# A change to a kernel

A Trainium2 kernel in Tile for eight cores. Each change is traced through the code before it is run; then its result is given, and at the end why.

## The inputs

From the reference program:

~~~python
D_MODEL = 1024
BATCH = 1
SEQ = 512
DEPTH = 1
DEC_BATCH = 1
DEC_SEQ = 1024
PAST_LEN = 128
HEAD_DIM = 64
N_Q_HEADS = 8
N_KV_HEADS = 2
GROUP = N_Q_HEADS // N_KV_HEADS
ATTN_W = N_Q_HEADS * HEAD_DIM
KV_W = N_KV_HEADS * HEAD_DIM
POOL_WINDOWS = (2, 4, 8, 16)
POOL_CH = 128
POOL_W = POOL_CH * len(POOL_WINDOWS)
MIX_W = ATTN_W + POOL_W
IN_W = ATTN_W + 2 * KV_W + POOL_W
D_FF = 4 * D_MODEL
PLE_DIM = 256
GRID_W = 64
ROPE_THETA = 10000.0
ROPE_PAIRS = HEAD_DIM // 4
Q_BLOCK = 128
EPS = 1e-6
kernel_name = "hybrid_gqa_pool_encoder"
_drawn_inputs = setup_float32
def setup_float32(seed: int = 0) -> dict:
    key = jax.random.key(0)
    ks = jax.random.split(key, 20)
    f32 = jnp.float32
    def nrm(k, shape, scale):
        return jax.random.normal(k, shape, f32) * scale
    def gain(k, shape):
        return 1.0 + 0.05 * jax.random.normal(k, shape, f32)
    return {
        "x_prompt": nrm(ks[0], (BATCH, SEQ, D_MODEL), 1.0),
        "x_sample": nrm(ks[1], (DEC_BATCH, DEC_SEQ, D_MODEL), 1.0),
        "p_prompt": nrm(ks[2], (DEPTH, BATCH, SEQ, PLE_DIM), 1.0),
        "p_sample": nrm(ks[3], (DEPTH, DEC_BATCH, DEC_SEQ, PLE_DIM), 1.0),
        "norm_mix_g": gain(ks[4], (DEPTH, D_MODEL)),
        "w_in": nrm(ks[5], (DEPTH, D_MODEL, IN_W), D_MODEL ** -0.5),
        "q_norm_g": gain(ks[6], (DEPTH, HEAD_DIM)),
        "k_norm_g": gain(ks[7], (DEPTH, HEAD_DIM)),
        "w_pool": nrm(ks[8], (DEPTH, len(POOL_WINDOWS), POOL_CH, POOL_CH), POOL_CH ** -0.5),
        "pool_scale": gain(ks[9], (DEPTH, POOL_W)),
        "w_out": nrm(ks[10], (DEPTH, MIX_W, D_MODEL), MIX_W ** -0.5),
        "norm_mlp_g": gain(ks[11], (DEPTH, D_MODEL)),
        "w_up": nrm(ks[12], (DEPTH, D_MODEL, D_FF), D_MODEL ** -0.5),
        "w_down": nrm(ks[13], (DEPTH, D_FF, D_MODEL), D_FF ** -0.5),
        "norm_ple_g": gain(ks[14], (DEPTH, D_MODEL)),
        "w_ple_gate": nrm(ks[15], (DEPTH, D_MODEL, D_MODEL), D_MODEL ** -0.5),
        "w_ple_proj": nrm(ks[16], (DEPTH, PLE_DIM, D_MODEL), PLE_DIM ** -0.5),
        "final_norm_g": gain(ks[17], (D_MODEL,)),
    }
def setup_float32(seed=0):
    import zlib
    import numpy as np
    out = dict(_drawn_inputs(seed))
    spreads = {}
    factors = {'q_norm_g': 8.0, 'k_norm_g': 8.0, 'norm_ple_g': 24.969}
    for name, (base, spread) in spreads.items():
        noise = np.random.default_rng([zlib.crc32(name.encode()), seed]).standard_normal(out[name].shape)
        drawn = base * np.exp(spread * noise) if base else spread * noise
        out[name] = __import__('jax').numpy.asarray(drawn.astype(out[name].dtype))
    for name, factor in factors.items():
        out[name] = (out[name] * factor).astype(out[name].dtype)
    return out
def setup_inputs():
    return {k: jnp.asarray(v).astype(jnp.bfloat16) for k, v in setup_float32(0).items()}
~~~

## The kernel

This version passes the check below. Parts that the changes do not touch are left out, as marked.

~~~python
import ml_dtypes
import numpy as np
import concourse.bass as bass
from concourse import mybir
from concourse.libnrt import PhysicalAddress, get_dma_mask_from_physical, logical_to_physical_core_id
BF = mybir.dt.bfloat16
HF = mybir.dt.float16
F32 = mybir.dt.float32
ACT = mybir.ActivationFunctionType
ALU = mybir.AluOpType
AX = mybir.AxisListType
SHARD = ("core_a", "core_b", "hbm")
GROUPS = [list(range(8))]
EPS = 1e-6
# ... lines 15 to 19 left out
def _routes(arm):
    node = arm.node_id_4 & 1
    first = arm.logical - arm.logical % 8
    phys = [logical_to_physical_core_id(first + r, node, trn_type="TRN2") for r in range(8)]
# ... lines 24 to 26 left out
    for r in sorted(range(8), key=lambda r: bin(masks[r]).count("1")):
# ... lines 28 to 31 left out
        pa = PhysicalAddress.from_phys(phys[r])
        out[r] = (pa.rid, pa.pnc, m)
    return arm.logical % 8, out
def _root_routes(arm):
    node = arm.node_id_4 & 1
    first = arm.logical - arm.logical % 8
    me, root = (logical_to_physical_core_id(c, node, trn_type="TRN2") for c in (arm.logical, first))
# ... lines 39 to 43 left out
def _rope_table(T):
    t = np.arange(T)
# ... lines 46 to 48 left out
    C = np.concatenate([np.cos(ar), np.cos(ar), np.cos(ac), np.cos(ac)], 1)
    S = np.concatenate([-np.sin(ar), np.sin(ar), -np.sin(ac), np.sin(ac)], 1)
    return np.stack([C / 8, S / 8, C, S], 1).astype(np.float32)
def _pool_bands():
    B = np.zeros((8, 224, 4, 192), np.float32)
    for r in range(8):
# ... lines 55 to 61 left out
        for g in range(4):
            h = 1 << g
            for rows, base, n, T, o in ((srow, 128 * r, 128, 1024, 0), (prow, 64 * r, 64, 512, 128)):
                for i in range(n):
                    t = base + i
                    lo, hi = max(t - h, 0), min(t + h, T)
                    for s in range(lo, hi):
                        B[r, rows[s], g, o + i] += 1.0 / (hi - lo)
                    B[r, rows[t], g, o + i] -= 1.0
    return B.astype(np.float16)
def kernel(tc, ins, outs):
# ... lines 73 to 77 left out
    idh_d = nc.inline_tensor(eye.astype(np.float16), name="ident_h")
    id4_d = nc.inline_tensor(np.tile(eye[:, None, :], (1, 4, 1)).astype(ml_dtypes.bfloat16), name="ident4")
    half = np.tile(eye[:, 0:64] + eye[:, 64:128], (1, 2))
    half_d = nc.inline_tensor(half, name="half_id")
    bm = np.zeros((4, 4, 128), np.float16)
    for j in range(4):
        bm[j, j] = 1.0 / 16
    bm_d = nc.inline_tensor(bm, name="bmask")
    def manual_dep(later, earlier, why):
        tc.add_manual_dep(
            later.ins,
            earlier.ins.name,
            mybir.DependencyInfo(mybir.DependencyClass.Sync, mybir.DependencyReason.DATA),
            reason=why,
        )
    x_s = ins["x_sample"][0]
    x_p = ins["x_prompt"][0]
    from contextlib import ExitStack
    with ExitStack() as top:
        cst = top.enter_context(tc.tile_pool(name="cst", bufs=1))
        wbig = top.enter_context(tc.tile_pool(name="wbig", bufs=1))
        psA = top.enter_context(tc.tile_pool(name="psA", bufs=2, space=bass.MemoryType.PSUM))
        psB = top.enter_context(tc.tile_pool(name="psB", bufs=4, space=bass.MemoryType.PSUM))
        def tA():
            return psA.tile([128, 1024], F32, name="A", tag="A")
        def tB(shape, dt=F32):
# ... lines 104 to 109 stand in the diff
        gmlp = cst.tile([128, 8], BF, name="gmlp")
        gple = cst.tile([128, 8], BF, name="gple")
        gqk = pa.tile([128, 4, 64], BF, name="gqk")
        with nc.allow_non_contiguous_dma(reason="gains"):
            nc.scalar.dma_start(gmix[:], ins["norm_mix_g"][0].rearrange("(k p) -> p k", p=128))
        for i, nm in enumerate(("q_norm_g", "k_norm_g")):
            nc.scalar.dma_start(gqk[:, 2 * i, :], ins[nm][0:1, :].broadcast_to([128, 64]))
        pid = nc.sync.partition_id()
        xS = cst.tile([128, 1024], BF, name="xS")
        nc.sync.dma_start(xS[:], x_s[bass.ds(pid * 128, 128), :])
        xA = pa.tile([96, 1024], BF, name="xA")
        nc.sync.dma_start(xA[0:64, :], x_p[bass.ds(pid * 64, 64), :])
        gp = nc.gpsimd.partition_id()
        nc.gpsimd.dma_start(xA[64:72, :], x_s[bass.ds((gp * 128 + 128) % 1024, 8), :])
        nc.gpsimd.dma_start(xA[72:80, :], x_s[bass.ds((gp * 128 + 1016) % 1024, 8), :])
        nc.gpsimd.dma_start(xA[80:88, :], x_p[bass.ds((gp * 64 + 64) % 512, 8), :])
        nc.gpsimd.dma_start(xA[88:96, :], x_p[bass.ds((gp * 64 + 504) % 512, 8), :])
        win = wbig.tile([128, 8, 1280], BF, name="win", tag="win")
        win_r = ins["w_in"][0].rearrange("(k p) n -> p k n", p=128)
        nc.sync.dma_start(win[:, :, 512:768], win_r[:, :, 512:768])
        rope_s = pa.tile([128, 4, 64], F32, name="rope_s")
        rope_p = pa.tile([64, 4, 64], F32, name="rope_p")
        nc.sync.dma_start(rope_s[:], rope_s_d[bass.ds(pid * 128, 128)])
        nc.sync.dma_start(rope_p[:], rope_p_d[bass.ds(pid * 64, 64)])
        nc.sync.dma_start(win[:, :, 0:512], win_r[:, :, 0:512])
        nc.sync.dma_start(win[:, :, 768:1280], win_r[:, :, 768:1280])
        bS = pa.tile([128, 4, 192], HF, name="bS")
        bA = pa.tile([96, 4, 192], HF, name="bA")
        band_r = band_d[bass.ds(pid, 1)].rearrange("a p g t -> (a p) g t")
        nc.sync.dma_start(bS[:], band_r[0:128])
        nc.sync.dma_start(bA[:], band_r[128:224])
        wpool = pa.tile([128, 4, 128], BF, name="wpool")
        nc.sync.dma_start(wpool[:], ins["w_pool"][0].rearrange("g c d -> c g d"))
        pS = pa.tile([128, 256], BF, name="pS")
        pP = pa.tile([64, 256], BF, name="pP")
        nc.sync.dma_start(pS[:], ins["p_sample"][0, 0])
        nc.sync.dma_start(pP[:], ins["p_prompt"][0, 0])
        wpl = pa.tile([128, 2, 1024], BF, name="wpl")
        nc.sync.dma_start(wpl[:], ins["w_ple_proj"][0].rearrange("(k p) n -> p k n", p=128))
        ident4 = cst.tile([128, 4, 128], BF, name="ident4")
        nc.sync.dma_start(ident4[:], id4_d[:, :, :])
        ident = ident4[:, 0, :]
        bmask = cst.tile([68, 4, 128], HF, name="bmask")
        nc.sync.dma_start(bmask[64:68], bm_d[:, :, :])
        half_id = cst.tile([128, 128], F32, name="half_id")
        nc.sync.dma_start(half_id[:], half_d[:, :])
        pscale = cst.tile([128, 4], BF, name="pscale")
        with nc.allow_non_contiguous_dma(reason="gains"):
            nc.sync.dma_start(pscale[:], ins["pool_scale"][0].rearrange("(k p) -> p k", p=128))
            nc.sync.dma_start(gmlp[:], ins["norm_mlp_g"][0].rearrange("(k p) -> p k", p=128))
            nc.sync.dma_start(gple[:], ins["norm_ple_g"][0].rearrange("(k p) -> p k", p=128))
        xP = cst.tile([128, 512], BF, name="xP")
        for c in range(2):
# ... lines 163 to 183 stand in the diff
        nc.scalar.activation(junk[:, 0:512], xS[:, 0:512], ACT.Square, accum_out=ss1[:, 0:1])
        nc.vector.scalar_tensor_tensor(
# ... lines 186 to 199 stand in the diff
                nc.gpsimd.tensor_copy(gv[:, w, 1, :, c, :], gv[:, w, 0, :, 1 - c, :])
        cs = {}
# ... lines 202 to 212 stand in the diff
                    tp[:, 4 * c : 4 * c + 4, 0:n],
# ... lines 214 to 221 stand in the diff
        vp = pa.tile([64, 2, 65], BF, name="vp")
        nc.gpsimd.memset(vl[:, :, 64:65], 1.0)
# ... lines 224 to 281 stand in the diff
                pieces = [(vl, vS[:, me], cc.sems[1]), (vp, vP[me % 2 * 64 : me % 2 * 64 + 64, me // 2], cc.sems[1])]
                for src, dst, sem in [(kTl, kTall[0:64, me], cc.sems[0])] + pieces:
                    cc.remote_dma_fused(
                        [
                            bass.RemoteDMATransfer(
                                dma_engine_mask=m,
                                srcs=[bass.Src(src[:])],
                                dsts=[bass.Dst(dst, rid=rid, pnc=pnc, write_sem=sem.sem)],
                            )
                            for rid, pnc, m in routes
                        ]
                    )
            cc.wait_inc(cc.sems[0], 16, acquire=[kTall[:]], expected_ns=8000)
            cc.wait_inc(cc.sems[1], 32, acquire=[vS[:], vP[:]], expected_ns=8000)
        wout = wbig.tile([128, 8, 1024], BF, name="wout", tag="wo")
        d = nc.sync.dma_start(wout[:], ins["w_out"][0].rearrange("(k p) n -> p k n", p=128))
        manual_dep(d, last_kv, "exchange first")
        up_r = ins["w_up"][0].rearrange("(k p) n -> p k n", p=128)
        dn_r = ins["w_down"][0].rearrange("(k p) n -> p k n", p=128)
        wup, wdn = [], [None] * 4
        for j in range(4):
# ... lines 303 to 335 stand in the diff
                nc.tensor.transpose(tp[:, h, :], qn["s"][:, 4 * g + h, :], ident_h[:])
            nc.scalar.copy(qS[0:64, g, :], tp[:].rearrange("p h t -> p (h t)"))
        tp = tB([64, 8, 64], HF)
        for h in range(8):
            nc.tensor.transpose(tp[:, h, :], qn["p"][:, h, :], ident_h[0:64, 0:64])
        nc.scalar.copy(qP[0:64, :], tp[:].rearrange("p h t -> p (h t)"))
        dT = pa.tile([128, 4, 192], HF, name="dT")
        for gg in range(2):
            dps = tB([128, 2, 192])
            for g in range(2):
                c0 = (2 * gg + g) * 128
# ... lines 347 to 368 stand in the diff
            ks = list(ks)
            first = ks[0] if first is None else first
            last = ks[-1] if last is None else last
            for k in ks:
                for c in range(2):
                    if S:
                        out, o, n = psS[:, c * 512 : (c + 1) * 512], 0, 128
                    else:
                        out, o, n = psP[c * 64 : (c + 1) * 64, :], 128, 64
                    nc.tensor.matmul(
                        out,
                        actT[:, k, o : o + n],
                        wt(k)[:, c * 512 : (c + 1) * 512],
                        start=k == first,
                        stop=k == last,
                    )
# ... lines 385 to 395 stand in the diff
        nmP = pa.tile([128, 4], BF, name="nmP")
        onS = pa.tile([128, 512], BF, name="onS")
        onP = pa.tile([128, 4, 64], BF, name="onP")
        id_all = ident4[:].rearrange("p a b -> p (a b)")
        bm_all = bmask[64:68].rearrange("p a b -> p (a b)")
        def max_s(h):
            g = h // 4
            sc = tA()
# ... lines 404 to 411 stand in the diff
            nc.vector.tensor_reduce(nmS[:, h : h + 1], sc[:], AX.X, ALU.max, negate=True)
# ... lines 413 to 419 stand in the diff
            rb = tB([128, 512])
            nc.tensor.matmul(rb[64:68, :], nm, id_all, start=True, stop=True)
            nc.vector.tensor_tensor(dst, rb[64:68, :], bm_all, ALU.mult)
        def finish_heads(o4, n, dst, nm):
            rec = pa.tile([128, n], F32, name="rec" + nm)
            nc.vector.reciprocal(rec[:], o4[:, :, 64])
            nc.vector.tensor_tensor(dst, o4[:, :, 0:64], rec[:].unsqueeze(2).to_broadcast([128, n, 64]), ALU.mult)
        def probs(sT):
            pe = pa.tile([128, 512], BF, name="pe", tag="pe", bufs=5)
            nc.scalar.activation(pe[:], sT[:], ACT.Exp)
# ... lines 430 to 436 stand in the diff
                nc.tensor.matmul(
                    o4[:, h, :],
                    pe[:, h * 128 : (h + 1) * 128],
                    vS[:, r, g, :],
                    start=r == 0 and h == 0,
                    stop=r == 7,
                    skip_group_check=True,
                )
        def scores_p(b):
            sT = tB([128, 512])
# ... lines 447 to 454 stand in the diff
            return probs(sT)
        def mix_p(o4, b, pe):
            for i in range(4):
                nc.tensor.matmul(
                    o4[:, i, :],
                    pe[:, i * 128 : (i + 1) * 128],
                    vP[:, b, i // 2, :],
                    start=b == 0 and i == 0,
# ... lines 463 to 472 stand in the diff
            max_s(4)
            augment(nmS[:, 0:4], qS[64:68, 0, :])
            o4 = tB([128, 4, 65])
            pes = [scores_s(0, 0), scores_s(0, 1)]
            for r in range(8):
                if r < 6:
                    if r % 2 == 0:
                        max_s(5 + r // 2)
                    pes.append(scores_s(0, r + 2))
                elif r == 6:
                    augment(nmS[:, 4:8], qS[64:68, 1, :])
                    nxt = [scores_s(1, 0)]
                else:
                    nxt.append(scores_s(1, 1))
                mix_s(o4, 0, r, pes[r])
            finish_heads(o4, 4, onS[:, 0:256].rearrange("p (h d) -> p h d", h=4), "s0")
            o4 = tB([128, 4, 65])
            pes = nxt
            for r in range(8):
                if r < 6:
                    if r < 4:
                        max_p(r)
                    pes.append(scores_s(1, r + 2))
                elif r == 6:
                    augment(nmP[:], qP[64:68, :])
                    nxt = [scores_p(0)]
                else:
                    nxt.append(scores_p(1))
                mix_s(o4, 1, r, pes[r])
            finish_heads(o4, 4, onS[:, 256:512].rearrange("p (h d) -> p h d", h=4), "s1")
# ... lines 503 to 515 stand in the diff
        mix_p(o4, 1, nxt[1])
        token_major(wo_k, oT, [6, 7], True, False, psS=ops, first=4, last=3)
        mix_p(o4, 2, nxt[2])
# ... lines 519 to 559 stand in the diff
                    tp[:, :, c * 64 : (c + 1) * 64],
# ... lines 561 to 572 stand in the diff
            ps = tB([128, per, n])
            for j in range(per):
                f = f0 + j
                for k in range(8):
                    nc.tensor.matmul(
                        ps[:, j, :],
                        wup[f // 8][:, k, f % 8 * 128 : f % 8 * 128 + 128],
                        mT[:, k, lo : lo + n],
                        start=k == 0,
                        stop=k == 7,
                    )
            t = lt.tile([128, per, n], BF, name="relu", tag="relu", bufs=3)
            nc.scalar.activation(t[:], ps[:], ACT.Relu)
            nc.vector.tensor_tensor(rT[:, f0 : f0 + per, lo : lo + n], t[:], t[:], ALU.mult)
# ... lines 587 to 593 stand in the diff
        nc.sync.dma_start(wgt[:], ins["w_ple_gate"][0].rearrange("(k p) n -> p k n", p=128))
        fg = lt.tile([128, 1024], BF, name="fg")
        fgP = lt.tile([128, 512], BF, name="fgP")
        nc.sync.dma_start(fg[:], ins["final_norm_g"][:].unsqueeze(0).broadcast_to([128, 1024]))
        for c in range(2):
            nc.sync.dma_start(
                fgP[c * 64 : (c + 1) * 64, :],
                ins["final_norm_g"][c * 512 : (c + 1) * 512].unsqueeze(0).broadcast_to([64, 512]),
            )
# ... lines 603 to 630 stand in the diff
                sends = [(src[:], dst[:, me], root)]
                if me:
                    sends += [(src[0:16, j : j + 8], dst[0:16, me, j : j + 8], own) for j in (0, 8, 16, 24)]
                for a, b, (rid, pnc, m) in sends:
                    cc.remote_dma_fused(
                        [
                            bass.RemoteDMATransfer(
                                dma_engine_mask=m,
                                srcs=[bass.Src(a)],
                                dsts=[bass.Dst(b, rid=rid, pnc=pnc, write_sem=sem.sem)],
                            )
# ... lines 642 to 656 stand in the diff
                nc.tensor.matmul(
                    gS[:, c * 512 : (c + 1) * 512],
                    nT[:, k, 0:128],
                    wgt[:, k, c * 512 : (c + 1) * 512],
# ... lines 661 to 676 stand in the diff
            nc.sync.dma_start(ys.rearrange("(r p) f -> p r f", p=128), recS[:])
            for c in range(2):
                nc.sync.dma_start(
                    yp.rearrange("(r t) f -> t r f", t=64)[:, :, c * 512 : (c + 1) * 512],
                    recP[c * 64 : (c + 1) * 64],
                )
~~~

## The check

Each version is built for the chip and then run in the instruction-level simulator with its race detector on. The run must end, and the outputs must be finite and agree with the reference within bounds. A version can fail by a data race, a semaphore race, a deadlock, NaN or inf, wrong values, a read of memory that it has not written, or a refusal by the build. The simulator fills memory that was never written with NaN and refuses most reads of bytes that still belong to an earlier tile. Tile gives a tile its slot at its first write; tiles of one tag take their slots in the order in which the code first writes them, while other ready work may be reordered; a deadlock over slots is found when the kernel is built.

## Change 1, to the kernel above

~~~diff
--- before.py
+++ after.py
@@ -104,6 +104,16 @@
             return psB.tile(shape, dt, name="B", tag="B")
         ph = ExitStack()
         pa = ph.enter_context(tc.tile_pool(name="pa", bufs=1))
+        order = top.enter_context(
+            tc.manual_schedule(
+                engines={
+                    mybir.EngineType.PE,
+                    mybir.EngineType.DVE,
+                    mybir.EngineType.Activation,
+                    mybir.EngineType.SP,
+                }
+            )
+        )
         ident_h = cst.tile([128, 128], HF, name="ident_h")
         nc.scalar.dma_start(ident_h[:], idh_d[:, :])
         gmix = cst.tile([128, 8], BF, name="gmix")
@@ -163,21 +173,26 @@
             nc.sync.dma_start(xP[c * 64 : (c + 1) * 64, :], x_p[bass.ds(pid * 64, 64), c * 512 : (c + 1) * 512])
         mhalf = cst.tile([128, 8], F32, name="mhalf")
         nc.gpsimd.memset(mhalf[:], -0.5)
-        def rstd_of(pool, ss, n, w, D, name):
+        minv = cst.tile([128, 1], F32, name="minv")
+        nc.gpsimd.memset(minv[:], -1.0)
+        def power(pool, ss, n, w, scale, eps, exps, name):
             v = pool.tile([n, w], F32, name=name + "_v")
-            nc.vector.tensor_scalar(v[:], ss, 1.0 / D, EPS, op0=ALU.mult, op1=ALU.add)
+            nc.vector.tensor_scalar(v[:], ss, scale, eps, op0=ALU.mult, op1=ALU.add)
             r = pool.tile([n, w], F32, name=name + "_r")
-            nc.gpsimd.tensor_tensor(r[:], v[:], mhalf[0:n, 0:w], ALU.pow)
+            nc.gpsimd.tensor_tensor(r[:], v[:], exps[0:n, 0:w], ALU.pow)
             return r
-        kTall = pa.tile([68, 8, 2, 192], HF, name="kTall")
+        kTall = pa.tile([128, 8, 2, 192], HF, name="kTall")
+        kP = pa.tile([128, 2, 512], HF, name="kP")
+        qS = pa.tile([128, 2, 512], HF, name="qS")
+        qP = pa.tile([128, 512], HF, name="qP")
         aT = pa.tile([128, 8, 224], HF, name="aT")
-        warm = pa.tile([128, 512], HF, name="warm")
+        warm = pa.tile([128, 512], HF, name="warm", tag="uS")
         nc.vector.memset(warm[:], 0.0)
         wps = tA()
         for _ in range(12):
             nc.tensor.matmul(wps[:, 0:512], warm[:, 0:128], warm[:], start=True, stop=True)
-        nc.vector.memset(kTall[64:68], 16.0)
-        junk = pa.tile([128, 1024], BF, name="junk", tag="junk")
+        nc.vector.memset(kTall[64:128], 16.0)
+        junk = pa.tile([128, 1024], BF, name="junk")
         ss1 = pa.tile([128, 4], F32, name="ss1")
         xnS = pa.tile([128, 1024], HF, name="xnS")
         xnA = pa.tile([96, 1024], HF, name="xnA")
@@ -186,14 +201,17 @@
             junk[:, 512:1024], xS[:, 512:1024], 1.0, xS[:, 512:1024], op0=ALU.mult, op1=ALU.mult, accum_out=ss1[:, 1:2]
         )
         nc.vector.tensor_add(ss1[:, 0:1], ss1[:, 0:1], ss1[:, 1:2])
-        rS = rstd_of(pa, ss1[:, 0:1], 128, 1, 1024, "n1s")
-        nc.vector.tensor_scalar(xnS[:], xS[:], rS[:, 0:1], None, op0=ALU.mult)
+        rS = power(pa, ss1[:, 0:1], 128, 1, 1.0 / 1024, EPS, mhalf, "n1s")
         rA = pa.tile([96, 2], F32, name="rA")
-        for lo, hi in ((0, 64), (64, 96)):
+        def rows_rstd(lo, hi):
             nc.scalar.activation(junk[lo:hi], xA[lo:hi], ACT.Square, accum_out=ss1[lo:hi, 2:3])
             nc.vector.tensor_scalar(rA[lo:hi, 0:1], ss1[lo:hi, 2:3], 1.0 / 1024, EPS, op0=ALU.mult, op1=ALU.add)
             nc.gpsimd.tensor_tensor(rA[lo:hi, 1:2], rA[lo:hi, 0:1], mhalf[lo:hi, 0:1], ALU.pow)
+        def rows_scale(lo, hi):
             nc.vector.tensor_scalar(xnA[lo:hi], xA[lo:hi], rA[lo:hi, 1:2], None, op0=ALU.mult)
+        rows_rstd(0, 64)
+        nc.vector.tensor_scalar(xnS[:], xS[:], rS[:, 0:1], None, op0=ALU.mult)
+        rows_scale(0, 64)
         gv = gqk[:].rearrange("p (w b) (h c i) -> p w b h c i", b=2, h=2, c=2)
         for w in range(2):
             for c in range(2):
@@ -202,11 +220,15 @@
         for nm, tb, n in (("s", rope_s, 128), ("p", rope_p, 64)):
             nc.gpsimd.tensor_tensor(tb[:], tb[:], gqk[0:n], ALU.mult)
             cs[nm] = tb
-        def transpose_gain(src, n, dst, g, dt=BF, p0=0):
+        nc.gpsimd.memset(qS[64:128], 0.0)
+        nc.gpsimd.memset(qP[64:128], 0.0)
+        def transposed(src, n, dt=BF, p0=0):
             tp = tB([128, 8, 128], dt)
             idt = (ident if dt == BF else ident_h[:])[p0:, p0:]
             for k in range(8):
                 nc.tensor.transpose(tp[:, k, 0:n], src[:, k * 128 : (k + 1) * 128], idt[0:n, 0:n])
+            return tp
+        def gained(tp, n, dst, g):
             for c in range(2):
                 nc.vector.tensor_tensor(
                     dst[:, 4 * c : 4 * c + 4, :],
@@ -214,8 +236,10 @@
                     g[:, 4 * c : 4 * c + 4].unsqueeze(2).to_broadcast([128, 4, n]),
                     ALU.mult,
                 )
-        transpose_gain(xnS[:], 128, aT[:, :, 0:128], gmix, HF)
-        transpose_gain(xnA[0:64], 64, aT[:, :, 128:192], gmix, HF)
+        tpS = transposed(xnS[:], 128, HF)
+        gained(tpS, 128, aT[:, :, 0:128], gmix)
+        tpP = transposed(xnA[0:64], 64, HF)
+        gained(tpP, 64, aT[:, :, 128:192], gmix)
         tok = {"s": (0, 128), "p": (128, 64)}
         kTl = pa.tile([64, 2, 192], HF, name="kTl")
         vl = pa.tile([128, 2, 65], BF, name="vl")
@@ -224,58 +248,78 @@
         nc.gpsimd.memset(vp[:, :, 64:65], 1.0)
         vS = pa.tile([128, 8, 2, 65], BF, name="vS")
         vP = pa.tile([128, 4, 2, 65], BF, name="vP")
-        def rope(nm, ps, H, which, n, out):
-            C = cs[nm][:, 2 * which, :]
-            S = cs[nm][:, 2 * which + 1, :].rearrange("p (h c i) -> p h c i", h=2, c=2)
-            key = "%s%d" % (nm, which)
-            sq = pa.tile([n, H, 64], F32, name="sq" + key, tag="sq%d" % which)
-            nc.scalar.activation(sq[:], ps.rearrange("p (h d) -> p h d", h=H), ACT.Square)
-            ss = pa.tile([n, H], F32, name="ss" + key)
-            nc.vector.tensor_reduce(ss[:], sq[:], AX.X, ALU.add)
-            r = rstd_of(pa, ss[:], n, H, 64, "r" + key)
-            t1 = pa.tile([n, H, 64], F32, name="t1" + key, tag="t1%d" % which)
-            t2 = pa.tile([n, H, 64], F32, name="t2" + key, tag="t2%d" % which)
-            nc.vector.tensor_tensor(
-                t1[:], ps.rearrange("p (h d) -> p h d", h=H), C.unsqueeze(1).to_broadcast([n, H, 64]), ALU.mult
-            )
-            p4 = ps.rearrange("p (h e c i) -> p h e c i", h=H, e=2, c=2)
-            t4 = t2[:].rearrange("p h (e c i) -> p h e c i", e=2, c=2)
-            for c in range(2):
+        class Rope:
+            def __init__(self, nm, ps, H, which, n, out):
+                self.nm, self.ps, self.H, self.which, self.n, self.out = nm, ps, H, which, n, out
+                self.key = "%s%d" % (nm, which)
+                self.sq = pa.tile([n, H, 64], F32, name="sq" + self.key, tag="sq%d" % which)
+                self.t1 = pa.tile([n, H, 64], F32, name="t1" + self.key, tag="t1%d" % which, bufs=1 + which)
+                self.t2 = pa.tile([n, H, 64], F32, name="t2" + self.key, tag="t2%d" % which)
+            def square(self):
+                nc.scalar.activation(self.sq[:], self.ps.rearrange("p (h d) -> p h d", h=self.H), ACT.Square)
+            def turn(self):
+                n, H, ps, t2 = self.n, self.H, self.ps, self.t2
+                C = cs[self.nm][:, 2 * self.which, :]
+                S = cs[self.nm][:, 2 * self.which + 1, :].rearrange("p (h c i) -> p h c i", h=2, c=2)
                 nc.vector.tensor_tensor(
-                    t4[:, :, :, c, :],
-                    p4[:, :, :, 1 - c, :],
-                    S[:, :, c, :].unsqueeze(1).to_broadcast([n, H, 2, 16]),
-                    ALU.mult,
-                )
-            nc.vector.tensor_add(t1[:], t1[:], t2[:])
-            nc.vector.tensor_tensor(out, t1[:], r[:].unsqueeze(2).to_broadcast([n, H, 64]), ALU.mult)
-        kvs, kns = {}, {}
-        for nm in ("s", "p"):
+                    self.t1[:], ps.rearrange("p (h d) -> p h d", h=H), C.unsqueeze(1).to_broadcast([n, H, 64]), ALU.mult
+                )
+                p4 = ps.rearrange("p (h e c i) -> p h e c i", h=H, e=2, c=2)
+                t4 = t2[:].rearrange("p h (e c i) -> p h e c i", e=2, c=2)
+                for c in range(2):
+                    nc.vector.tensor_tensor(
+                        t4[:, :, :, c, :],
+                        p4[:, :, :, 1 - c, :],
+                        S[:, :, c, :].unsqueeze(1).to_broadcast([n, H, 2, 16]),
+                        ALU.mult,
+                    )
+            def rstd(self):
+                ss = pa.tile([self.n, self.H], F32, name="ss" + self.key)
+                nc.vector.tensor_reduce(ss[:], self.sq[:], AX.X, ALU.add)
+                self.r = power(pa, ss[:], self.n, self.H, 1.0 / 64, EPS, mhalf, "r" + self.key)
+            def add(self):
+                nc.vector.tensor_add(self.t1[:], self.t1[:], self.t2[:])
+            def scale(self):
+                nc.vector.tensor_tensor(
+                    self.out, self.t1[:], self.r[:].unsqueeze(2).to_broadcast([self.n, self.H, 64]), ALU.mult
+                )
+        kvs, kns, qps, qn = {}, {}, {}, {}
+        def kv_proj(nm):
             o, n = tok[nm]
             kv = kvs[nm] = tB([n, 256])
             for k in range(8):
                 nc.tensor.matmul(kv[:], aT[:, k, o : o + n], win[:, k, 512:768], start=k == 0, stop=k == 7)
             kns[nm] = pa.tile([n, 2, 64], HF, name="kn" + nm)
-            rope(nm, kv[:, 0:128], 2, 1, n, kns[nm][:])
+            rp = Rope(nm, kv[:, 0:128], 2, 1, n, kns[nm][:])
+            rp.square()
             nc.scalar.copy(
                 (vl if nm == "s" else vp)[:, :, 0:64], kv[:, 128:256].rearrange("p (g d) -> p g d", g=2)
             )
-        qps = tA()
+            return rp
         def q_proj(nm):
             o, n = tok[nm]
-            c0 = 0 if nm == "s" else 512
+            qp = qps[nm] = tA()
             for k in range(8):
-                nc.tensor.matmul(
-                    qps[0:n, c0 : c0 + 512], aT[:, k, o : o + n], win[:, k, 0:512], start=k == 0, stop=k == 7
-                )
-        q_proj("s")
+                nc.tensor.matmul(qp[0:n, 0:512], aT[:, k, o : o + n], win[:, k, 0:512], start=k == 0, stop=k == 7)
+            qn[nm] = pa.tile([n, 8, 64], HF, name="qn" + nm)
+            return Rope(nm, qp[0:n, 0:512], 8, 0, n, qn[nm][:])
+        ks = kv_proj("s")
+        kp = kv_proj("p")
+        ks.turn()
+        ks.rstd()
+        ks.add()
+        kp.turn()
+        ks.scale()
+        kp.rstd()
+        kp.add()
+        kp.scale()
+        qs = q_proj("s")
         tp = tB([64, 2, 192], HF)
         for nm in ("s", "p"):
             o, n = tok[nm]
             for g in range(2):
                 nc.tensor.transpose(tp[:, g, o : o + n], kns[nm][:, g, :], ident_h[0:n, 0:n])
         last_kv = nc.scalar.copy(kTl[:], tp[:])
-        q_proj("p")
         with tc.collective(replica_groups=GROUPS, shared_outs=[kTall[:], vS[:], vP[:]], sems=2) as cc:
             for arm in tc.SwitchCoreId([mybir.EngineType.Pool], n=256):
                 me, routes = _routes(arm)
@@ -303,33 +347,45 @@
             wup.append(wbig.tile([128, 8, 1024], BF, name="wup%d" % j, tag="up%d" % j))
             for c in range(2):
                 a, b = c * 512, (c + 1) * 512
-                d = nc.sync.dma_start(wup[j][:, :, a:b], up_r[:, :, j * 1024 + a : j * 1024 + b])
-                manual_dep(d, last_kv, "exchange first")
+                nc.sync.dma_start(wup[j][:, :, a:b], up_r[:, :, j * 1024 + a : j * 1024 + b])
         def load_down(j, pool, tag):
             t = wdn[j] = pool.tile([128, 8, 1024], BF, name="wdn%d" % j, tag=tag)
             for c in range(2):
-                d = nc.sync.dma_start(t[:, 4 * c : 4 * c + 4, :], dn_r[:, j * 8 + 4 * c : j * 8 + 4 * c + 4, :])
-                manual_dep(d, last_kv, "exchange first")
-        for j, tag in ((0, "win"), (1, "dn0"), (2, "dn1")):
+                nc.sync.dma_start(t[:, 4 * c : 4 * c + 4, :], dn_r[:, j * 8 + 4 * c : j * 8 + 4 * c + 4, :])
+        for j, tag in ((0, "dn0"), (1, "dn1"), (2, "win")):
             load_down(j, wbig, tag)
         wdn_k = lambda k: wdn[k // 8][:, k % 8, :]
-        qS = pa.tile([68, 2, 512], HF, name="qS")
-        qP = pa.tile([68, 512], HF, name="qP")
-        qn = {}
-        for nm in ("s", "p"):
-            o, n = tok[nm]
-            c0 = 0 if nm == "s" else 512
-            qn[nm] = pa.tile([n, 8, 64], HF, name="qn" + nm)
-            rope(nm, qps[0:n, c0 : c0 + 512], 8, 0, n, qn[nm][:])
-        transpose_gain(xnA[64:96], 32, aT[:, :, 192:224], gmix, HF, 64)
         oT = cst.tile([128, 8, 192], BF, name="oT")
-        uS = pa.tile([128, 512], HF, name="uS")
+        uS = pa.tile([128, 512], HF, name="uS", tag="uS")
         uA = pa.tile([96, 512], HF, name="uA")
-        for u, o, n in ((uS, 0, 128), (uA, 128, 96)):
+        qp_ = q_proj("p")
+        qs.square()
+        qs.turn()
+        rows_rstd(64, 96)
+        rows_scale(64, 96)
+        tpH = transposed(xnA[64:96], 32, HF, 64)
+        gained(tpH, 32, aT[:, :, 192:224], gmix)
+        qs.rstd()
+        qs.add()
+        qp_.square()
+        def u_proj(u, o, n):
             up_ = tB([n, 512])
             for k in range(8):
                 nc.tensor.matmul(up_[:], aT[:, k, o : o + n], win[:, k, 768:1280], start=k == 0, stop=k == 7)
             nc.scalar.copy(u[:], up_[:])
+        u_proj(uS, 0, 128)
+        qs.scale()
+        qp_.turn()
+        qp_.rstd()
+        qp_.add()
+        qp_.scale()
+        u_proj(uA, 128, 96)
+        pT = pa.tile([128, 2, 192], BF, name="pT")
+        tpp = tB([128, 2, 192], BF)
+        for k in range(2):
+            nc.tensor.transpose(tpp[:, k, 0:128], pS[:, k * 128 : (k + 1) * 128], ident)
+            nc.tensor.transpose(tpp[:, k, 128:192], pP[:, k * 128 : (k + 1) * 128], ident[0:64, 0:64])
+        nc.scalar.copy(pT[:], tpp[:])
         for g in range(2):
             tp = tB([64, 4, 128], HF)
             for h in range(4):
@@ -347,22 +403,6 @@
                 nc.tensor.matmul(dps[:, g, :], uS[:, c0 : c0 + 128], bS[:, 2 * gg + g, :], start=True, stop=False)
                 nc.tensor.matmul(dps[:, g, :], uA[:, c0 : c0 + 128], bA[:, 2 * gg + g, :], start=False, stop=True)
             nc.scalar.copy(dT[:, 2 * gg : 2 * gg + 2, :], dps[:])
-        for gg in range(2):
-            yp = tB([128, 2, 192])
-            for g in range(2):
-                nc.tensor.matmul(yp[:, g, :], wpool[:, 2 * gg + g, :], dT[:, 2 * gg + g, :], start=True, stop=True)
-            nc.vector.tensor_tensor(
-                oT[:, 4 + 2 * gg : 6 + 2 * gg, :],
-                yp[:],
-                pscale[:, 2 * gg : 2 * gg + 2].unsqueeze(2).to_broadcast([128, 2, 192]),
-                ALU.mult,
-            )
-        pT = pa.tile([128, 2, 192], BF, name="pT")
-        tpp = tB([128, 2, 192], BF)
-        for k in range(2):
-            nc.tensor.transpose(tpp[:, k, 0:128], pS[:, k * 128 : (k + 1) * 128], ident)
-            nc.tensor.transpose(tpp[:, k, 128:192], pP[:, k * 128 : (k + 1) * 128], ident[0:64, 0:64])
-        nc.scalar.copy(pT[:], tpp[:])
         pleS = cst.tile([128, 1024], F32, name="pleS")
         pleP = cst.tile([128, 512], F32, name="pleP")
         def token_major(wt, actT, ks, S, P, psS=None, psP=None, first=None, last=None):
@@ -385,11 +425,20 @@
         pl = tA()
         token_major(lambda k: wpl[:, k, :], pT, range(2), True, False, psS=pl)
         nc.scalar.activation(pleS[:], pl[:], ACT.Copy, scale=0.5)
+        for gg in range(2):
+            yp = tB([128, 2, 192])
+            for g in range(2):
+                nc.tensor.matmul(yp[:, g, :], wpool[:, 2 * gg + g, :], dT[:, 2 * gg + g, :], start=True, stop=True)
+            nc.vector.tensor_tensor(
+                oT[:, 4 + 2 * gg : 6 + 2 * gg, :],
+                yp[:],
+                pscale[:, 2 * gg : 2 * gg + 2].unsqueeze(2).to_broadcast([128, 2, 192]),
+                ALU.mult,
+            )
         pl2 = tB([128, 512])
         token_major(lambda k: wpl[:, k, :], pT, range(2), False, True, psP=pl2)
         nc.scalar.activation(pleP[:], pl2[:], ACT.Copy, scale=0.5)
-        kP = pa.tile([68, 2, 512], HF, name="kP")
-        nc.vector.tensor_copy(
+        nc.gpsimd.tensor_copy(
             kP[:].rearrange("p g (r t) -> p g r t", r=8), kTall[:, :, :, 128:192].rearrange("p r g t -> p g r t")
         )
         nmS = pa.tile([128, 8], BF, name="nmS")
@@ -404,8 +453,8 @@
             for c in range(2):
                 nc.tensor.matmul(
                     sc[:, c * 512 : (c + 1) * 512],
-                    qS[0:64, g, (h % 4) * 128 : (h % 4 + 1) * 128],
-                    kTall[0:64, 4 * c : 4 * c + 4, g, 0:128],
+                    qS[:, g, (h % 4) * 128 : (h % 4 + 1) * 128],
+                    kTall[:, 4 * c : 4 * c + 4, g, 0:128],
                     start=True,
                     stop=True,
                 )
@@ -413,7 +462,7 @@
         def max_p(i):
             sc = tA()
             nc.tensor.matmul(
-                sc[:, 0:512], qP[0:64, i * 128 : (i + 1) * 128], kP[0:64, i // 2, :], start=True, stop=True
+                sc[:, 0:512], qP[:, i * 128 : (i + 1) * 128], kP[:, i // 2, :], start=True, stop=True
             )
             nc.vector.tensor_reduce(nmP[:, i : i + 1], sc[:, 0:512], AX.X, ALU.max, negate=True)
         def augment(nm, dst):
@@ -430,7 +479,7 @@
             return pe
         def scores_s(g, r):
             sT = tB([128, 512])
-            nc.tensor.matmul(sT[:], kTall[0:68, r, g, 0:128], qS[0:68, g, :], start=True, stop=True)
+            nc.tensor.matmul(sT[:], kTall[:, r, g, 0:128], qS[:, g, :], start=True, stop=True)
             return probs(sT)
         def mix_s(o4, g, r, pe):
             for h in range(4):
@@ -447,8 +496,8 @@
             for g in range(2):
                 nc.tensor.matmul(
                     sT[:, g * 256 : (g + 1) * 256],
-                    kP[0:68, g, b * 128 : (b + 1) * 128],
-                    qP[0:68, g * 256 : (g + 1) * 256],
+                    kP[:, g, b * 128 : (b + 1) * 128],
+                    qP[:, g * 256 : (g + 1) * 256],
                     start=True,
                     stop=True,
                 )
@@ -463,10 +512,6 @@
                     stop=b == 3,
                     skip_group_check=True,
                 )
-        order = ExitStack()
-        order.enter_context(
-            tc.manual_schedule(engines={mybir.EngineType.PE, mybir.EngineType.DVE, mybir.EngineType.Activation})
-        )
         with nc.allow_low_precision(reason="row max rounded to bf16, the same in numerator and denominator"):
             for h in range(4):
                 max_s(h)
@@ -503,13 +548,11 @@
         wo_k = lambda k: wout[:, k, :]
         ops = tA()
         to = tB([128, 4, 128], BF)
-        for k in range(2):
-            nc.tensor.transpose(to[:, k, :], onS[:, k * 128 : (k + 1) * 128], ident)
         o4 = tB([128, 4, 65])
         token_major(wo_k, oT, [4, 5], True, False, psS=ops, first=4, last=3)
         nxt.append(scores_p(2))
         mix_p(o4, 0, nxt[0])
-        for k in range(2, 4):
+        for k in range(4):
             nc.tensor.transpose(to[:, k, :], onS[:, k * 128 : (k + 1) * 128], ident)
         nc.vector.tensor_copy(oT[:, 0:4, 0:128], to[:])
         nxt.append(scores_p(3))
@@ -519,41 +562,36 @@
         mix_p(o4, 3, nxt[3])
         finish_heads(o4, 4, onP[:], "p")
         token_major(wo_k, oT, range(4), True, False, psS=ops, first=4)
+        opp = tB([128, 512])
+        token_major(wo_k, oT, [4, 5, 6, 7], False, True, psP=opp, last=3)
         to = tB([64, 4, 128], BF)
         for i in range(4):
             nc.tensor.transpose(to[:, i, :], onP[:, i, :], ident)
         nc.scalar.copy(oT[0:64, 0:4, 128:192], to[:, :, 0:64])
         nc.scalar.copy(oT[64:128, 0:4, 128:192], to[:, :, 64:128])
-        opp = tB([128, 512])
-        token_major(wo_k, oT, [4, 5, 6, 7, 0, 1, 2, 3], False, True, psP=opp)
-        order.close()
         ph.close()
         lt = top.enter_context(tc.tile_pool(name="lt", bufs=1, reuse_waits="tile"))
         load_down(3, lt, "dn3")
         hS = lt.tile([128, 1024], F32, name="hS")
         hP = lt.tile([128, 512], F32, name="hP")
-        def rstd_rows(h, w, prompt, nm):
+        mS = lt.tile([128, 1024], BF, name="mS", tag="mS")
+        mP = lt.tile([128, 512], BF, name="mP", tag="mP")
+        mT = lt.tile([128, 8, 192], BF, name="mT", tag="T")
+        def square_rows(h, w, nm):
             jk = lt.tile([128, w], BF, name="jk", tag="jk%d" % w)
             ss = lt.tile([128, 1], F32, name="ss" + nm)
             nc.scalar.activation(jk[:], h, ACT.Square, accum_out=ss[:])
-            if not prompt:
-                return rstd_of(lt, ss[:], 128, 1, 1024, nm)
+            return ss
+        def both_halves(ss):
             tot = tB([128, 1])
             nc.tensor.matmul(tot[:], half_id[:], ss[:], start=True, stop=True)
-            return rstd_of(lt, tot[:], 128, 1, 1024, nm)
-        def normed(h, prompt, nm):
-            w = 512 if prompt else 1024
-            r = rstd_rows(h, w, prompt, nm)
-            m = lt.tile([128, w], BF, name="m" + nm, tag="m%d" % w)
-            nc.vector.tensor_scalar(m[:], h, r[:, 0:1], None, op0=ALU.mult)
-            return m
-        def to_T(m, prompt, dst, g):
-            if not prompt:
-                transpose_gain(m[:], 128, dst[:, :, 0:128], g)
-                return
+            return tot
+        def transposed_p(m):
             tp = tB([128, 4, 128], BF)
             for k in range(4):
                 nc.tensor.transpose(tp[:, k, :], m[:, k * 128 : (k + 1) * 128], ident)
+            return tp
+        def gained_p(tp, dst, g):
             for c in range(2):
                 nc.vector.tensor_tensor(
                     dst[:, 4 * c : 4 * c + 4, 128:192],
@@ -561,12 +599,17 @@
                     g[:, 4 * c : 4 * c + 4].unsqueeze(2).to_broadcast([128, 4, 64]),
                     ALU.mult,
                 )
-        mT = lt.tile([128, 8, 192], BF, name="mT", tag="T")
+        for c in range(2):
+            s = slice(c * 512, (c + 1) * 512)
+            nc.vector.tensor_add(mS[:, s], ops[:, s], xS[:, s])
+        token_major(wo_k, oT, range(4), False, True, psP=opp, first=4)
+        tp = transposed(mS[:], 128)
+        gained(tp, 128, mT[:, :, 0:128], gmlp)
+        nc.vector.tensor_add(mP[:], opp[:], xP[:])
         nc.vector.tensor_add(hS[:], ops[:], xS[:])
-        mS = normed(hS[:], False, "n2s")
+        ssS = square_rows(hS[:], 1024, "n2s")
         nc.vector.tensor_add(hP[:], opp[:], xP[:])
-        to_T(mS, False, mT, gmlp)
-        mP = normed(hP[:], True, "n2p")
+        ssP = square_rows(hP[:], 512, "n2p")
         rT = lt.tile([128, 32, 192], BF, name="rT")
         def up(lo, n, f0):
             per = 512 // n
@@ -587,7 +630,11 @@
         for f0 in range(0, 32, 4):
             up(0, 128, f0)
             if f0 == 0:
-                to_T(mP, True, mT, gmlp)
+                tpP2 = transposed_p(mP)
+                gained_p(tpP2, mT, gmlp)
+                r2S = power(lt, ssS[:], 128, 1, 1.0 / 1024, EPS, minv, "n2s")
+                totP = both_halves(ssP)
+                r2P = power(lt, totP[:], 128, 1, 1.0 / 1024, EPS, minv, "n2p")
         for f0 in range(0, 32, 8):
             up(128, 64, f0)
         wgt = wbig.tile([128, 8, 1024], BF, name="wgt", tag="wo")
@@ -603,28 +650,13 @@
         recS = wbig.tile([128, 8, 1024], BF, name="recS", tag="up0")
         recP = wbig.tile([128, 8, 512], BF, name="recP", tag="up1")
         nT = lt.tile([128, 8, 192], BF, name="nT", tag="T")
-        oS = lt.tile([128, 1024], BF, name="oS", tag="m1024")
-        oP = lt.tile([128, 512], BF, name="oP", tag="m512")
-        def finish(h, prompt, ps, ple, gain, out, nm):
-            w = 512 if prompt else 1024
-            nc.vector.tensor_add(h, h, ple)
-            th = lt.tile([128, w], F32, name="th" + nm)
-            ss = lt.tile([128, w // 512], F32, name="ss" + nm)
-            jk = lt.tile([128, w], BF, name="jk", tag="jk%d" % w)
-            for c in range(w // 512):
-                s = slice(c * 512, (c + 1) * 512)
-                nc.scalar.activation(th[:, s], ps[:, s], ACT.Tanh, scale=0.5)
-                nc.vector.tensor_mul(th[:, s], th[:, s], ple[:, s])
-                nc.vector.tensor_add(h[:, s], h[:, s], th[:, s])
-                nc.scalar.activation(jk[:, s], h[:, s], ACT.Square, accum_out=ss[:, c : c + 1])
-            if prompt:
-                tot = tB([128, 1])
-                nc.tensor.matmul(tot[:], half_id[:], ss[:], start=True, stop=True)
-                r = rstd_of(lt, tot[:], 128, 1, 1024, nm)
-            else:
-                nc.vector.tensor_add(ss[:, 0:1], ss[:, 0:1], ss[:, 1:2])
-                r = rstd_of(lt, ss[:, 0:1], 128, 1, 1024, nm)
-            nc.vector.scalar_tensor_tensor(out, h, r[:, 0:1], gain, op0=ALU.mult, op1=ALU.mult)
+        nS = lt.tile([128, 1024], BF, name="nS", tag="mS")
+        nP = lt.tile([128, 512], BF, name="nP", tag="mP")
+        oS = lt.tile([128, 1024], BF, name="oS")
+        oP = lt.tile([128, 512], BF, name="oP")
+        thS = lt.tile([128, 1024], F32, name="thS")
+        thP = lt.tile([128, 512], F32, name="thP")
+        ssF = lt.tile([128, 3], F32, name="ssF")
         def send(cc, src, dst, sem):
             for arm in tc.SwitchCoreId([mybir.EngineType.Pool], n=256):
                 me, root, own = _root_routes(arm)
@@ -642,15 +674,27 @@
                         ]
                     )
             cc.wait_inc(sem, 64, acquire=[dst[:]])
+        def gate(h, th, ps, ple, r, s, ss):
+            jk = lt.tile([128, 512], BF, name="jk", tag="jk512")
+            nc.scalar.activation(th[:, s], ps[:, s], ACT.Tanh, scale=r)
+            nc.vector.tensor_mul(th[:, s], th[:, s], ple[:, s])
+            nc.vector.tensor_add(h[:, s], h[:, s], th[:, s])
+            nc.scalar.activation(jk[:], h[:, s], ACT.Square, accum_out=ss)
+        L, R = slice(0, 512), slice(512, 1024)
         wg_k = lambda k: wgt[:, k, :]
         dS = tA()
         token_major(wdn_k, rT, range(32), True, False, psS=dS)
-        nc.vector.tensor_add(hS[:], dS[:], hS[:])
-        nS = normed(hS[:], False, "n3s")
+        for s in (L, R):
+            nc.vector.scalar_tensor_tensor(nS[:, s], dS[:, s], r2S[:, 0:1], hS[:, s], op0=ALU.mult, op1=ALU.add)
         dP = tB([128, 512])
-        token_major(wdn_k, rT, range(16), False, True, psP=dP, last=31)
-        to_T(nS, False, nT, gple)
-        token_major(wdn_k, rT, range(16, 20), False, True, psP=dP, first=0, last=31)
+        token_major(wdn_k, rT, range(12), False, True, psP=dP, last=31)
+        tp = transposed(nS[:], 128)
+        gained(tp, 128, nT[:, :, 0:128], gple)
+        nc.vector.scalar_tensor_tensor(hS[:], dS[:], r2S[:, 0:1], hS[:], op0=ALU.mult, op1=ALU.add)
+        ss3S = square_rows(hS[:], 1024, "n3s")
+        r3S = power(lt, ss3S[:], 128, 1, 4.0 / 1024, 4 * EPS, mhalf, "n3s")
+        nc.vector.tensor_add(hS[:], hS[:], pleS[:])
+        token_major(wdn_k, rT, range(12, 18), False, True, psP=dP, first=0, last=31)
         gS = tA()
         for c in range(2):
             for k in range(8):
@@ -661,16 +705,27 @@
                     start=k == 0,
                     stop=k == 7,
                 )
-        token_major(wdn_k, rT, range(20, 32), False, True, psP=dP, first=0)
-        finish(hS[:], False, gS[:], pleS[:], fg[:], oS[:], "n4s")
+            gate(hS, thS, gS, pleS, r3S[:, 0:1], (L, R)[c], ssF[:, c : c + 1])
+        token_major(wdn_k, rT, range(18, 32), False, True, psP=dP, first=0)
+        nc.vector.tensor_add(ssF[:, 0:1], ssF[:, 0:1], ssF[:, 1:2])
+        r4S = power(lt, ssF[:, 0:1], 128, 1, 1.0 / 1024, EPS, mhalf, "n4s")
+        nc.vector.scalar_tensor_tensor(oS[:], hS[:], r4S[:, 0:1], fg[:], op0=ALU.mult, op1=ALU.mult)
         with tc.collective(replica_groups=GROUPS, shared_outs=[recS[:], recP[:]], sems=2) as cc:
             send(cc, oS, recS, cc.sems[0])
-            nc.vector.tensor_add(hP[:], dP[:], hP[:])
-            nP = normed(hP[:], True, "n3p")
-            to_T(nP, True, nT, gple)
+            nc.vector.scalar_tensor_tensor(nP[:], dP[:], r2P[:, 0:1], hP[:], op0=ALU.mult, op1=ALU.add)
+            tp = transposed_p(nP)
+            gained_p(tp, nT, gple)
+            nc.vector.scalar_tensor_tensor(hP[:], dP[:], r2P[:, 0:1], hP[:], op0=ALU.mult, op1=ALU.add)
+            ss3P = square_rows(hP[:], 512, "n3p")
+            tot = both_halves(ss3P)
+            r3P = power(lt, tot[:], 128, 1, 4.0 / 1024, 4 * EPS, mhalf, "n3p")
+            nc.vector.tensor_add(hP[:], hP[:], pleP[:])
             gP = tB([128, 512])
             token_major(wg_k, nT, range(8), False, True, psP=gP)
-            finish(hP[:], True, gP[:], pleP[:], fgP[:], oP[:], "n4p")
+            gate(hP, thP, gP, pleP, r3P[:, 0:1], L, ssF[:, 2:3])
+            tot = both_halves(ssF[:, 2:3])
+            r4P = power(lt, tot[:], 128, 1, 1.0 / 1024, EPS, mhalf, "n4p")
+            nc.vector.scalar_tensor_tensor(oP[:], hP[:], r4P[:, 0:1], fgP[:], op0=ALU.mult, op1=ALU.mult)
             send(cc, oP, recP, cc.sems[1])
         yp, ys = outs[0][0], outs[1][0]
         with tc.If(pid == 0):
~~~

### Trace

1. Hunks in order.
 - Hunk 1: `tc.manual_schedule` now covers PE, DVE, Activation and SP from the start to the exit of `top`.
 - Hunk 2: `rstd_of` becomes `power` with `minv`; `kTall`, `kP`, `qS` and `qP` have 128 partitions; `warm` takes tag `uS`.
 - Hunks 3 to 5: first norm reordered; `transpose_gain` split in two; `qS[64:128]` and `qP[64:128]` zeroed.
 - Hunk 6: `rope` becomes a class; `t11` gets two slots; `qps` becomes two psA tiles.
 - Hunk 7: most manual deps removed; down weights go to `dn0`, `dn1`, `win`; q, halo and u work interleaved.
 - Hunks 8 to 13: `pT` and `yp` moved; `kP` copied on Pool; scores contract over 128 rows.
 - Hunks 14 to 16: `onS` transposes merged; `opp` accumulation split around `to`; the MLP runs on unnormalised rows.
 - Hunks 17 to 20: `finish` becomes `gate`, with `nS`/`mS`, `nP`/`mP` and `nT`/`mT` sharing tags.

2. Wider contraction: are rows 64 to 127 written, and harmless? `nc.vector.memset(kTall[64:128], 16.0)` fills the key side and `nc.gpsimd.memset(qS[64:128], 0.0)` the query side. `kP[:]` is copied from all partitions of `kTall`, so its upper rows are 16. Rows 68 to 127 contribute 16 times 0. Rows 64 to 67 must still be zero while maxima are taken. For g=0, `max_s(0..3)` precede `augment(nmS[:, 0:4], ...)`. For g=1, head 4 comes first, heads 5, 6 and 7 come at r=0, 2 and 4, and the augment comes at r=6. `max_p(0..3)` run at r=0..3, before the augment at r=6. This closes, with -max/16 times 16 giving -max.

3. Pool and `kP`: source and destination are both SBUF, so the Trainium skill's rule that GpSimd has no PSUM access is not met. The copy follows both `cc.wait_inc` lines, with `acquire=[kTall[:]]`, so the remote rows have landed; partitions map to themselves.

4. Single-slot tags of the k path under fixed engine order. `sq1` has one slot: `ks.square` writes it, and `kp.square` must wait for the reduce in `ks.rstd`. On DVE `ks.turn` and `ks.rstd` come before anything of `kp`, and need only PE and ACT work already issued. `t21` has one slot: `ks.add` precedes `kp.turn`. `t11` would block if single, because `kp.turn` writes before `ks.scale` reads; `bufs=1 + which` gives two. No cycle.

5. The q path: `sq0`, `t10` and `t20` have one slot each. `qs.rstd` and `qs.add` precede `qp_.square`, and `qs.scale` precedes `qp_.turn`. ACT `qp_.square` waits for the reduce in `qs.rstd`, which sits on DVE behind `gained(tpH, ...)`. That needs PE transposes of `xnA[64:96]`, which need `rows_scale(64, 96)`, fed by an ACT Square issued before `qp_.square`. PE reaches `tpH` right after `q_proj("p")`. The chain always goes back in program order, so it closes.

6. PSUM slots early on. psA: `wps`, `qps["s"]`, then `qps["p"]` in the freed first slot, then `pl` after `qs.turn`. psB: `tpS`, `tpP`, kv s, kv p fill four; the k transpose takes the slot of `tpS`, released by the DVE gain. `tpH`, `up_` twice and `tpp` follow, each reader issued before the next slot is needed. `sc` then alternates the two psA slots, freed by the max reductions.

7. Can `load_down(2, wbig, "win")` block? Its DMA stands before `q_proj("p")` and both `u_proj`, which still read `win`. SP now stalls there until those matmuls finish. Ahead on SP are `wout`, `wup`, `wdn0` and `wdn1`; behind are `load_down(3)`, `wgt`, the final gains and the output. The u matmuls read only `aT` and `win`, and `win` is loaded much earlier. `load_down(3)` waits for `pa` tiles used by attention, whose loads are all before the stall. `wgt` in tag `wo` stands after every `wout` reader. No cycle.

8. Attention tail. `to` is first written after `mix_p(o4, 0, nxt[0])`; `finish_heads` for s1 was issued earlier, so `onS` is available and the previous `o4` is free. `ops` keeps one accumulation: start at k=4, then 5, 6, 7, and 0 to 3 with stop at 3. `opp` starts at k=4, does 5, 6, 7 with `last=3`, and the later call does 0 to 3 with `first=4`. Its two halves lie in different quadrant pairs, so each start clears its own bits. The intervening `to` and `tp` have other banks. ACT fills `oT[..., 128:192]` before the last `opp` call. Closed.

9. MLP algebra: relu(r·x)² = r²·relu(x)². `minv` makes `r2S` equal (mean+eps)^-1 = r². `nS = dS * r2S + hS` is the residual. The gate uses `4.0 / 1024, 4 * EPS` with power -0.5, that is 0.5·rstd, as a per-partition `scale=r`, which the Trainium skill allows for ACTIVATE. `pleS` was scaled by 0.5, so adding `pleS` and tanh·`pleS` forms the sigmoid gate. The prompt's `both_halves` sums both column halves. bf16 rounding before rather than after a row scale has the same relative size.

10. In-place use of `hS`: `nS` reads both halves before `hS` is updated; `square_rows` is recorded before `hS += pleS`, so the add follows it. Each DVE instruction has at most one PSUM input, such as `dS`, `dP`, `ops` or `opp`. `dP` does k 0 to 11, 12 to 17 and 18 to 31 with `first=0` and stop at 31. `gate` inside the c loop reads one 512-column bank of `gS` while PE fills the other.

11. Late tags: `nS` needs `mS` transposes finished, `nT` needs every `up` read of `mT` finished, and both precede on PE. `dS` and `gS` take the two psA slots once `hS` has read `ops`. `jk512` reuse is ordered on ACT. In psB, `dP` holds one slot while `tp` uses another.

12. SBUF per partition, visible tiles, small ones padded to 32 bytes. `wbig`: 20480 + 16384 + 65536 + 32768 = 135168. `cst`: 15104 + 6×32 = 15296. `lt`: `dn3` 16384, `rT` 12288, `hS` and `hP` 6144, `mS` and `mP` 3072, `T` 3072, `jk` 3072, `relu` 3072, `fg` and `fgP` 3072, `oS` and `oP` 3072, `thS` and `thP` 6144, giving 59392; 17 small tiles add 544. The sum is 210400. The Trainium skill gives about 208 KiB, so about 2,400 bytes remain. `pa`, near 53 KB, is closed before `lt` opens.

13. Start quadrants: `rows_scale(64, 96)` takes `xA` and `rA` from 64, and the new two-input DVE operations start at 0. Removing `manual_dep` on the up and down loads drops only a timing order; their tiles keep data dependencies.

14. Weighing: no fault was found. What remains open is how the manual schedule treats the collectives and `tc.If(pid == 0)` now inside it, which no printed line settles. The riskiest new access is the zero-padded `qS[:, g, ...]` read in `max_s`, closed by `nc.gpsimd.memset(qS[64:128], 0.0)` and the augments coming after the maxima. The forecast is that it passes.

Verdict before the run: it passes the check (chance of passing: 77 in 100).

### Result

The version passed the check.

## Why change 1 passed

A near version deadlocked:

~~~text
concourse.bass_interp.DeadlockException: Deadlock detected!
Tile t1p1_270 (needed by I-284, InstTensorTensor from kernel.py::264) is waiting for a slot of tag 't11' of pool 'pa' (bufs=1); all of that tag's slots are held by t1s1_255.
If the tiles on a line above must be live at the same time, raise bufs= for their tag or give some of them another tag.
Core 0, ins I-285, InstTensorTensor from kernel.py::270 deadlocked waiting for instruction I-284, InstTensorTensor from kernel.py::264 to start in instruction I-285
Core 0, ins I-286, InstTensorTensor from kernel.py::270 deadlocked waiting for instruction I-285, InstTensorTensor from kernel.py::270 to start in instruction I-286
[cut]
~~~

From that version to this one:

~~~diff
--- before.py
+++ after.py
@@ -187,5 +187,5 @@
         qP = pa.tile([128, 512], HF, name="qP")
         aT = pa.tile([128, 8, 224], HF, name="aT")
-        warm = pa.tile([128, 512], HF, name="warm")
+        warm = pa.tile([128, 512], HF, name="warm", tag="uS")
         nc.vector.memset(warm[:], 0.0)
         wps = tA()
@@ -254,5 +254,5 @@
                 self.key = "%s%d" % (nm, which)
                 self.sq = pa.tile([n, H, 64], F32, name="sq" + self.key, tag="sq%d" % which)
-                self.t1 = pa.tile([n, H, 64], F32, name="t1" + self.key, tag="t1%d" % which)
+                self.t1 = pa.tile([n, H, 64], F32, name="t1" + self.key, tag="t1%d" % which, bufs=1 + which)
                 self.t2 = pa.tile([n, H, 64], F32, name="t2" + self.key, tag="t2%d" % which)
             def square(self):
@@ -357,5 +357,5 @@
         wdn_k = lambda k: wdn[k // 8][:, k % 8, :]
         oT = cst.tile([128, 8, 192], BF, name="oT")
-        uS = pa.tile([128, 512], HF, name="uS")
+        uS = pa.tile([128, 512], HF, name="uS", tag="uS")
         uA = pa.tile([96, 512], HF, name="uA")
         qp_ = q_proj("p")
~~~

The riskiest place is the interleaved k rope. DVE is in `manual_schedule`, so it keeps the written order: `ks.add()`, `kp.turn()`, `ks.scale()`. `kp.turn()` makes the first write of the prompt's `t1`, yet `ks.scale()` has still to read the sample's `t1`, and both carry tag `t11`. `bufs=1 + which` gives that tag two slots for `which` = 1, so the first write need not wait.

The near version left the tag at the pool's `bufs=1`. Its message names this pair: `t1p1_270`, needed by I-284, waits for a slot of `t11` that `t1s1_255` holds. The slot can be freed only after `ks.scale()`, which stands behind I-284 on the same engine, and I-285 and I-286 queue behind it.

The rule comes from the message together with the code's fixed order: tiles of one tag that are live at once need that many slots. The order of `scale` behind `turn` is in the code; the message's printed part does not name the `scale` instruction.

One slot suffices elsewhere: `ks.add()` has read `t21` before `kp.turn()` writes it, and `qs.scale()` precedes `qp_.turn()` for `t10`. In the kernel before the change each `rope` call ended its use of `t1` before the next began.

The trace in hindsight. The forecast was right. Step 4 decided it: it said `t11` "would block if single", which is the near version's deadlock.

Step 12 is false where it says "`pa`, near 53 KB": the visible `pa` tiles, with small ones padded to 32 bytes, add to 61728 bytes. With 135168 and 15296 that makes 212192 of about 212,800, so about 600 bytes remain while `pa` is open, less than the about 2,400 it found for `lt`.

Step 11 is too wide in "`dS` and `gS` take the two psA slots once `hS` has read `ops`": `dS` can take the slot of the last `max_p`.

Three smaller slips change nothing in the verdict. Step 1 numbers the hunks up to 20, but the diff has 21; the last one rewrites the gate calls and the prompt tail. Step 4 says `ks.turn` and `ks.rstd` "need only PE and ACT work", but `ks.turn` also reads the rope table that Pool scales in `nc.gpsimd.tensor_tensor(tb[:], tb[:], gqk[0:n], ALU.mult)`. Step 8 calls `tp` intervening, but only `to` stands between the two `opp` calls; `tp` is written after the last `opp` matmul.

The pass settles step 14's doubt about collectives and `tc.If` under the manual schedule, for the simulator only; a chip was not run.

To carry over. When calls are interleaved under a fixed engine order, compare for each shared tag the next tile's first write with the last use, read or write, of the tile before it, and count the slots live between them. Then add up the space in the phase where the widened pool is open.
